# A change to a kernel

A Trainium2 kernel in raw Bass. Each change is traced through the code before it is run; then its result is given, and at the end why.

## The inputs

From the reference program:

~~~python
D_MODEL = 1024
BATCH = 1
SEQ = 512
DEPTH = 1
DEC_BATCH = 8
DEC_SEQ = 4
PAST_LEN = 2048
PAGE_SIZE = 128
HEAD_DIM = 64
NSA_HEADS = 8
NSA_KV_HEADS = 2
NSA_REP = NSA_HEADS // NSA_KV_HEADS
CMP_STRIDE = 16
CMP_BLOCK = 2 * CMP_STRIDE
CMP_HIDDEN = 2 * HEAD_DIM
SEL_BLOCK = 64
SEL_TOPN = 16
NSA_WINDOW = 512
NSA_QBLOCK = 64
DIL_HEADS = 4
DIL_CONFIGS = ((128, 1), (512, 4), (2048, 16))
N_DIL = 3
DIL_QBLOCK = 128
ROPE_THETA = 500000.0
ROPE_DIM = HEAD_DIM // 4
N_GROUPS = 4
EXPERTS_PER_GROUP = 8
N_EXPERTS = N_GROUPS * EXPERTS_PER_GROUP
EXPERT_TOPK = 2
EXPERT_FF = 256
MOE_BLOCK = 128
RMS_EPS = 1e-6
NSA_Q_DIM = NSA_HEADS * HEAD_DIM
NSA_KV_DIM = NSA_KV_HEADS * HEAD_DIM
DIL_DIM = DIL_HEADS * HEAD_DIM
SPLIT_POINTS = (NSA_Q_DIM,
                NSA_Q_DIM + 6 * NSA_KV_DIM,
                NSA_Q_DIM + 6 * NSA_KV_DIM + 3 * NSA_HEADS,
                NSA_Q_DIM + 6 * NSA_KV_DIM + 3 * NSA_HEADS + 3 * N_DIL * DIL_DIM)
~~~

The reference program's inputs, by name, type and shape:

~~~text
x_prompt: float32 [1, 512, 1024]
x_sample: float32 [8, 4, 1024]
cache_nsa_paged: float32 [1, 160, 128, 4, 2, 64]
cache_nsa_win: float32 [1, 8, 512, 2, 2, 64]
cache_dil_w128: float32 [1, 8, 128, 2, 4, 64]
cache_dil_w512: float32 [1, 8, 512, 2, 4, 64]
cache_dil_w2048: float32 [1, 8, 2048, 2, 4, 64]
page_table: int32 [8, 16]
norm_mix: float32 [1, 1024]
w_in: float32 [1, 1024, 5656]
cmp_pe_k: float32 [1, 32, 64]
cmp_w1_k: float32 [1, 2048, 128]
cmp_w2_k: float32 [1, 128, 64]
cmp_pe_v: float32 [1, 32, 64]
cmp_w1_v: float32 [1, 2048, 128]
cmp_w2_v: float32 [1, 128, 64]
w_branch_nsa: float32 [1, 512, 1024]
w_branch_dil: float32 [1, 256, 1024]
w_out: float32 [1, 1024, 1024]
norm_ffn: float32 [1, 1024]
router_grp_w: float32 [1, 1024, 4]
router_grp_b: float32 [1, 4]
router_exp_w: float32 [1, 1024, 32]
router_exp_b: float32 [1, 32]
expert_w_up: float32 [1, 32, 1024, 512]
expert_w_down: float32 [1, 32, 256, 1024]
norm_final: float32 [1024]
~~~

## The kernel

This version passes the check below. Parts that the changes do not touch are left out, as marked.

~~~python
import concourse.bass as bass
from concourse import mybir
from contextlib import ExitStack
import numpy as np
F32, I32, BF16 = mybir.dt.float32, mybir.dt.int32, mybir.dt.bfloat16
ALU, ACT, AX = mybir.AluOpType, mybir.ActivationFunctionType, mybir.AxisListType
P = 128
D = 1024
KD = D // P
TP, BS, SS = 512, 8, 4
TS = BS * SS
T = TP + TS
NT = TP // P
ROWS = [P] * NT + [TS]
# ... lines 15 to 68 left out
    def __init__(self, eng, sem, base=None):
        self.eng, self.sem, self.base, self.n = eng, sem, base, 0
# ... lines 71 to 83 left out
def product_of_parts(pe, out, lhsT, rhs, first, last):
# ... lines 85 to 87 left out
    return pe.matmul(out, a[1], b[0], start=False, stop=last)
def bc(ap, axis, shape):
    return ap.unsqueeze(axis).to_broadcast(shape)
class Program:
# ... lines 92 to 103 left out
    def sem(self, name):
        self.used.append(self.nc.alloc_semaphore(name=name))
        return self.used[-1]
# ... lines 107 to 123 left out
    def norm_and_project(self, rows, gain, s_x, s_gain, hT, hT_rest, hS, w, wu, wr, s_w, beside, tables_loaded):
# ... lines 125 to 128 left out
        with ExitStack() as s:
# ... lines 130 to 138 left out
            s_h = self.sem("mix_h_ready")
            s_tp = self.sem("mix_transposed")
# ... lines 141 to 152 left out
            with nc.Block() as block:
# ... lines 154 to 168 left out
                def _(pe):
# ... lines 170 to 178 left out
                    def transposes(t):
                        n = ROWS[t]
                        pe.wait_ge(s_h, t + 1)
                        if t >= 2:
                            pe.wait_ge(s_hT, 2 * t - 2)
                        for k in range(KD):
                            ins = pe.transpose(turned(t, k // 4)[:, k % 4, :n], rows[:n, t, D + k * P:D + (k + 1) * P], self.ident[:n, :n])
                            if k % 4 == 3:
                                ins.then_inc(s_tp, 1)
# ... lines 188 to 243 left out
                def _(act):
                    def rms(t):
                        n = ROWS[t]
# ... lines 247 to 252 left out
                    def copy_turned(t):
                        for half in range(2):
                            act.wait_ge(s_tp, 2 * t + half + 1)
                            part = slice(4 * half, 4 * half + 4)
                            if t == NT:
                                act.copy(hS[:, part, :], turned(t, half)[:, :, :ROWS[t]])
                            act.copy(hT[:, part, t * P:t * P + ROWS[t]], turned(t, half)[:, :, :ROWS[t]]).then_inc(s_ev, 1)
# ... lines 260 to 276 left out
                def _(dve):
                    link = Link(dve, s_norm)
                    def norm(t):
                        n = ROWS[t]
# ... lines 281 to 283 left out
                        dve.scalar_tensor_tensor(rows[:n, t, D:2 * D], rows[:n, t, 0:D], inv, gain[:n, :], ALU.mult, ALU.mult).then_inc(s_h, 1)
                    def split_hT(t):
                        tok = slice(t * P, t * P + ROWS[t])
                        for half in range(2):
                            part = slice(4 * half, 4 * half + 4)
                            dve.wait_ge(s_ev, 2 * t + half + 1)
                            rest_part(dve, hT_rest[:, part, tok], turned(t, half)[:, :, :ROWS[t]], hT[:, part, tok]).then_inc(s_hT, 1)
# ... lines 291 to 341 left out
    def finish_rows(self, rows, qrot, src, kcT, vc, hT, hT_rest, sg):
# ... lines 343 to 345 left out
        with ExitStack() as s:
# ... lines 347 to 352 left out
            s_tp, s_h, s_g = self.sem("pc_transposed"), self.sem("pc_hidden_summed"), self.sem("pc_gelu_done")
# ... lines 354 to 368 left out
            with nc.Block() as block:
# ... lines 370 to 413 left out
                def _(pe):
# ... lines 415 to 421 left out
                    def hidden(kv):
# ... lines 423 to 426 left out
                        ins.then_inc(s_h, 1)
# ... lines 428 to 431 left out
                    for kv in range(2):
# ... lines 433 to 436 left out
                        ins.then_inc(s_tp, 1)
# ... lines 438 to 453 left out
                def _(act):
# ... lines 455 to 463 left out
                    for t in range(NT + 1):
                        act.copy(qrot[:ROWS[t], t, :], rows[:ROWS[t], t, 0:QD]).then_inc(s_qc, 1)
                    for t in range(NT + 1):
                        g = rows[:ROWS[t], t, C_GATE:C_DIL]
# ... lines 468 to 470 left out
                    act.wait_ge(s_tp, 2)
# ... lines 472 to 474 left out
                    for kv in range(2):
                        act.wait_ge(s_h, kv + 1)
# ... lines 477 to 502 left out
                def _(dve):
# ... lines 504 to 506 left out
                    def rotate_dil(t):
                        rotate(dve, 1, t, t, rows[:ROWS[t], t, C_DIL:C_MRG].rearrange(
# ... lines 509 to 514 left out
                    dve.wait_ge(s_tp, 1)
# ... lines 516 to 529 left out
                def _(pool):
                    for t in range(NT + 1):
                        m = ROWS[t]
# ... lines 533 to 546 left out
    def first_loads(self, rows, gain, w):
# ... lines 548 to 556 left out
        def load_x(sp, t):
            sp.dma_start(rows[:ROWS[t], t, 0:D], self.x_src[t]).then_inc(s_x[t], 16)
# ... lines 559 to 1272 left out
    def sample_dilated(self, oT):
# ... lines 1274 to 1277 left out
        with ExitStack() as s:
# ... lines 1279 to 1300 left out
            s_tp = self.sem("sd_k_transposed")
# ... lines 1302 to 1322 left out
            with self.nc.Block() as block:
                @block.sync
                def _(sp):
                    def next_keys(m, kind):
                        sp.wait_ge(s_tp, 4 * m + 4)
# ... lines 1328 to 1339 left out
                def _(pool):
                    pool.memset(pTz[:, :, :, :], 0.0).then_inc(s_zp, 1)
                    pool.wait_ge(s_tp, 8 * M)
# ... lines 1343 to 1345 left out
                def _(pe):
                    def trans(n):
# ... lines 1348 to 1351 left out
                        for b in range(4):
# ... lines 1353 to 1356 left out
                            ins.then_inc(s_tp, 1)
# ... lines 1358 to 1451 left out
                def copies(eng, copy, which, n):
# ... lines 1453 to 1455 left out
                    for b in (which, which + 2):
                        eng.wait_ge(s_tp, 4 * n + b + 1)
# ... lines 1458 to 1545 left out
    def sample_nsa(self, oT):
# ... lines 1547 to 1557 left out
        for n in range(BS):
            order = [("k", 0), ("v", 0), ("s", 0), ("k", 1), ("v", 1), ("s", 1)]
            if n == BS - 1:
                order = [("k", 0), ("v", 0), ("k", 1), ("v", 1), ("s", 0), ("s", 1)]
            for j, (kind, h) in enumerate(order):
# ... lines 1563 to 1602 left out
        with ExitStack() as s:
# ... lines 1604 to 1636 left out
            s_tp = self.sem("sn_transposed")
# ... lines 1638 to 1656 left out
            with self.nc.Block() as block:
                @block.sync
                def _(sp):
                    last = BS - 1
                    g = 2 * last - 1
                    sp.wait_ge(s_tp, 2 * place["s", last - 1, 1] + 2)
                    sp.wait_ge(s_ar, x_units_to(place["v", last - 1, 1]) + 1)
                    sp.wait_ge(s_v, g + 1)
                    self.load_branch(sp, "nsa")
                    sp.wait_ge(s_mm, products_to(place["v", last, 1]))
                    self.load_branch(sp, "dil")
                    sp.wait_ge(s_mm, products_to(place["s", last, 1]))
                    self.load_gates(sp, 0)
                @block.gpsimd
                def _(pool):
                    for g in range(1, RAW):
                        self.gather_half(pool, g)
                    for g in range(RAW, 2 * BS):
                        n, h = divmod(g - RAW, 2)
                        pool.wait_ge(s_tp, 2 * place["s", n, h] + 2)
# ... lines 1677 to 1683 left out
                def _(pe):
# ... lines 1685 to 1687 left out
                    def transposes(u):
# ... lines 1689 to 1702 left out
                        for bank in range(2):
# ... lines 1704 to 1719 left out
                            ins.then_inc(s_tp, 1)
# ... lines 1721 to 1851 left out
                def free_rows(eng, n):
                    if n >= 4 and n % 2 == 0:
                        eng.wait_ge(s_tp, 2 * place["c", n // 2 - 2, 0] + 2)
# ... lines 1855 to 1860 left out
                def _(act):
                    def copies(u):
                        kind, n, h, _ = units[u]
                        a = tp[2 * (u % 2):2 * (u % 2) + 2]
                        if kind in "kv":
                            x_free(act, u)
                            for bank in range(2):
                                act.wait_ge(s_tp, 2 * u + 1 + bank)
# ... lines 1869 to 1871 left out
                        act.wait_ge(s_tp, 2 * u + 2)
# ... lines 1873 to 1914 left out
                    def ahead_out(f):
                        name, pair = ahead[f]
                        act.wait_ge(s_am, f + 1)
                        if f == 0:
                            g = 2 * BS - 2
                            act.wait_ge(s_tp, 2 * place["s", BS - 1, 0] + 2)
# ... lines 1921 to 1959 left out
                def _(dve):
# ... lines 1961 to 1965 left out
                    def arrange(u):
                        kind, n, h, _ = units[u]
                        if kind in "kv":
                            x, g = x_units_to(u), 2 * n + h
                            dve.wait_ge(self.s_raw[g % RAW], 16 * (g // RAW + 1))
                            if x >= 2:
                                old = [v for v, unit in enumerate(units) if unit[0] in "kv"][x - 2]
                                dve.wait_ge(s_tp, 2 * old + 2)
# ... lines 1974 to 1976 left out
                    def copies(u):
# ... lines 1978 to 1987 left out
                        dve.wait_ge(s_tp, 2 * u + 1)
# ... lines 1989 to 2143 left out
                            normalize_compressed(p)
                            max_of_blocks(p)
                            select_blocks(p)
                            max_of_selected_blocks(p)
                            mask_scores(p, 0, s_nm)
                            mask_scores(p, 1, s_nm)
                        if kind == "c":
                            outputs(n)
                    outputs_out(PAIRS - 2)
                    copies(last_tail)
                    copies(last_tail + 1)
                    outputs(PAIRS - 1)
                    outputs_out(PAIRS - 1)
    def mix_places(self):
        at = -(-self.nc.sbuf_base // 32) * 32
        half = 4 * KD * T
        assert at + half <= self.gates_at
        self.gates.append(self.nc.alloc_sbuf_tensor_at("mx_gates1", [P, 2, KD // 2, T], F32, offset=at))
        return self.nc.alloc_sbuf_tensor_at("mx_products", [P, 2, T], F32, offset=self.gates_at + half)
    def branch_places(self, gates_at):
        slot = 4 * STRIDE // 2 * 4 * KVD
        self.w_br = {"nsa": self.nc.alloc_sbuf_tensor_at("mx_w_nsa", [P, QD // P, D], F32, offset=self.sn_raw_at + slot),
                     "dil": self.nc.alloc_sbuf_tensor_at("mx_w_dil", [P, DD // P, D], F32, offset=self.xT_at)}
        self.branch_chunks = {"nsa": (0, QD // P), "dil": (QD // P, DD // P)}
        self.s_br = {name: self.nc.alloc_semaphore(name=f"mx_branch_w_{name}_loaded") for name in self.w_br}
        self.ahead = self.nc.alloc_sbuf_tensor_at("mx_ahead", [P, 2, KD, AHEAD], F32, offset=self.sn_raw_at + 2 * slot)
        self.gates_at = gates_at
        self.gates = [self.nc.alloc_sbuf_tensor_at("mx_gates0", [P, 2, KD // 2, T], F32, offset=gates_at)]
        self.s_gates = [self.nc.alloc_semaphore(name=f"mx_gates_loaded{h}") for h in range(2)]
    def load_gates(self, sp, h):
        for ab in range(2):
            m0 = ab * KD + h * KD // 2
            sp.dma_start(self.gates[h][:, ab, :, :], self.merge_d[m0:m0 + KD // 2].rearrange("m p t -> p m t")).then_inc(self.s_gates[h], 16)
    def load_branch(self, sp, name):
        sp.dma_start(self.w_br[name][:, :, :], self.i[f"w_branch_{name}"][0].rearrange("(k p) c -> p k c", p=P)).then_inc(self.s_br[name], 16)
    def load_w_up(self, sp, wu, slot, e):
        up = self.i["expert_w_up"][0]
        for u in range(2):
            sp.dma_start(wu[slot][:, u], up[bass.ds(e[u], 1)].rearrange("o (p k) f -> p (o k) f", p=P)).then_inc(self.s_wu[slot], 16)
    def load_w_up_of(self, sp, wu, slot, u, e):
        up = self.i["expert_w_up"][0]
        sp.dma_start(wu[slot][:, u], up[e].rearrange("(p k) f -> p k f", p=P)).then_inc(self.s_wu[slot], 16)
    def load_w_up_half(self, sp, wu, slot, e, half, sem):
        up = self.i["expert_w_up"][0]
        rows = slice(half * KD // 2, (half + 1) * KD // 2)
        for u in range(2):
            sp.dma_start(wu[slot][:, u, rows], up[e[u]].rearrange("(p k) f -> p k f", p=P)[:, rows]).then_inc(sem, 16)
    def load_w_down(self, sp, wd, slot, e):
        down = self.i["expert_w_down"][0]
        for u in range(2):
            sp.dma_start(wd[slot][:, u], down[bass.ds(e[u], 1)].rearrange("o (p c) f -> p (o c) f", p=P)).then_inc(self.s_wd[slot], 16)
    def mix(self, oT, x2, gain, pr, wo_late, wu, wd, h2, lg, ms):
        nc = self.nc
        R = T - AHEAD
        HK = KD // 2
        QT = D // 4
        L = NG + NE
        LAST = 2 * NT
        order = [NT] + list(range(NT))
        with ExitStack() as s:
            mixT = h2T = self.sb(s, "mx_mixT", [P, KD, (NT + 1) * P])
            wo = [self.sb(s, "mx_w_out", [P, KD // 2, D]), wo_late]
            assert nc.sbuf_base <= self.sn_raw_at + 4 * STRIDE // 2 * 4 * KVD
            ps = self.ps(s, "mx_ps", [P, 8, 512])
            logits = ps[:, 3, 0:(NT + 1) * L].rearrange("p (t l) -> p t l", l=L)
            s_p = [self.sem(f"mx_{name}_summed") for name in ("nsa", "dil")]
            s_a = self.sem("mx_ahead_gated")
            s_r = self.sem("mx_rest_gated")
            s_v = self.sem("mx_mixed")
            s_wo = self.sem("mx_w_out_loaded")
            s_x = self.sem("mx_x_loaded")
            s_mt = self.sem("mx_residual_summed")
            s_xr = self.sem("mx_x2_ready")
            s_gain = self.sem("ffn_gain_loaded")
            s_router = self.sem("router_inputs_loaded")
            s_sq, s_rms = self.sem("ffn_squares_summed"), self.sem("ffn_rms_ready")
            s_h = self.sem("ffn_h_ready")
            s_st = self.s_h2 = [self.sem(f"ffn_h_stored{j}") for j in range(3)]
            s_tp = self.sem("ffn_transposed")
            s_ev = [self.sem("ffn_hT_by_dve"), self.sem("ffn_hT_by_act")]
            s_pad = self.sem("ffn_hT_padded")
            s_l = self.sem("rt_logits_summed")
            s_dve = self.sem("ffn_dve_chain")
            self.s_hz = self.sem("ex_h_zeroed")
            self.s_rb = self.sem("rt_ones_and_earlier_cast")
            self.s_wu = [self.sem(f"ex_w_up_loaded{pair}") for pair in range(RING)]
            self.s_wd = [self.sem(f"ex_w_down_loaded{pair}") for pair in range(RING)]
            def turned(i, half):
                return ps[:, 4 + 2 * (i % 2) + half, :].rearrange("p (a r) -> p a r", a=4)
            with nc.Block() as block:
                @block.sync
                def _(sp):
                    for waited in self.uncredited:
                        sp.sem_inc(waited, CREDIT)
                    self.load_gates(sp, 1)
                    w_out = self.i["w_out"][0].rearrange("(k p) c -> p k c", p=P)
                    for half in range(2):
                        sp.dma_start(wo[half][:, :, :], w_out[:, half * HK:(half + 1) * HK, :]).then_inc(s_wo, 16)
                    for t in range(NT + 1):
                        sp.dma_start(x2[:ROWS[t], t, :], self.x_src[t]).then_inc(s_x, 16)
                    sp.dma_start(gain[:, :], self.i["norm_ffn"][0].partition_broadcast(P)).then_inc(s_gain, 16)
                    wr, bias = self.wr, self.router_bias
                    sp.dma_start(wr[:, :, 0:NG], self.i["router_grp_w"][0].rearrange("(k p) g -> p k g", p=P)).then_inc(s_router, 16)
                    sp.dma_start(wr[:, :, NG:NG + NE], self.i["router_exp_w"][0].rearrange("(k p) g -> p k g", p=P)).then_inc(s_router, 16)
                    sp.dma_start(bias[:, 0:NG], self.i["router_grp_b"][0].partition_broadcast(P)).then_inc(s_router, 16)
                    sp.dma_start(bias[:, NG:NG + NE], self.i["router_exp_b"][0].partition_broadcast(P)).then_inc(s_router, 16)
                    sp.dma_start(self.rs[:, :], self.c["route"]).then_inc(s_router, 16)
                    sp.wait_ge(s_v, KD)
                    self.load_w_up(sp, wu, 0, (0, 1))
                    self.load_w_down(sp, wd, 0, (0, 1))
                    self.load_w_down(sp, wd, 1, (2, 3))
                    self.load_w_down(sp, wd, 2, (4, 5))
                    self.load_w_up_of(sp, wu, 1, 1, 3)
# ... lines 2257 to 2262 stand in the diff
                @block.tensor
                def _(pe):
                    for m in range(KD):
                        for p, name in enumerate(("nsa", "dil")):
                            c0, n = self.branch_chunks[name]
                            if m == 0:
                                pe.wait_ge(self.s_br[name], 16)
                            if m >= 4:
                                pe.wait_ge(s_r, m - 3)
                            for c in range(n):
                                ins = pe.matmul(ps[:, 2 * (m % 4) + p, 0:R], self.w_br[name][:, c, m * P:(m + 1) * P],
                                                oT[:, c0 + c, AHEAD:T], start=c == 0, stop=c == n - 1)
                            ins.then_inc(s_p[p], 1)
                    def residual(n):
                        if n >= 3:
                            pe.wait_ge(s_xr, n - 2)
                        for k in range(KD):
                            if n == 0:
                                pe.wait_ge(s_v, k + 1)
                                for j in range(4):
                                    ins = pe.matmul(ps[32 * j:32 * j + 32, 0, 0:QT], mixT[:, k, TP:T],
                                                    wo[k // HK][:, k % HK, j * QT:(j + 1) * QT], start=k == 0, stop=k == KD - 1)
                                continue
                            t, half = divmod(n - 1, 2)
                            ins = pe.matmul(ps[:, n % 3, :], mixT[:, k, t * P:(t + 1) * P],
                                            wo[k // HK][:, k % HK, half * 512:(half + 1) * 512], start=k == 0, stop=k == KD - 1)
                        ins.then_inc(s_mt, 1)
                    def transposes(i):
                        n = ROWS[order[i]]
                        pe.wait_ge(s_h, i + 1)
                        if i >= 2:
                            pe.wait_ge(s_ev[0], i - 1)
                            pe.wait_ge(s_ev[1], i - 1)
                        for k in range(KD):
                            if i == NT and k == HK:
                                pe.wait_ge(s_h, i + 2)
                            ins = pe.transpose(turned(i, k // 4)[:, k % 4, :n], h2[:n, i % 3, k * P:(k + 1) * P], self.ident[:n, :n])
                            if k % 4 == 3:
                                ins.then_inc(s_tp, 1)
                    def router(i):
                        t = order[i]
                        pe.wait_ge(s_ev[0], i + 1)
                        pe.wait_ge(s_ev[1], i + 1)
                        for k in range(KD):
                            ins = pe.matmul(logits[:, t, :], h2T[:, k, t * P:(t + 1) * P], self.wr[:, k, :], start=k == 0, stop=k == KD - 1)
                        return ins
                    pe.wait_ge(s_wo, 32)
                    pe.wait_ge(s_r, KD)
                    residual(0)
                    for t in range(NT):
                        residual(2 * t + 1)
                        if t == NT - 1:
                            residual(2 * t + 2)
                            transposes(t)
                        else:
                            transposes(t)
                            residual(2 * t + 2)
                        if t == 0:
                            pe.wait_ge(s_router, 80)
                            pe.wait_ge(s_pad, 1)
                        router(t)
                    transposes(NT)
                    router(NT).then_inc(s_l, 1)
                @block.gpsimd
                def _(pool):
                    pool.wait_ge(s_v, KD)
# ... lines 2329 to 2338 stand in the diff
                        t = order[i]
                        n = ROWS[t]
                        act.wait_ge(s_xr, 2 * i + 1)
                        if i == 0:
                            act.wait_ge(s_v, KD)
                        else:
                            act.wait_ge(s_sq, i)
                        if i >= 3:
                            act.wait_ge(s_st[i % 3], 16 * (i // 3))
                            act.wait_ge(s_tp, 2 * (i - 3) + 2)
                        act.activation(h2[:n, i % 3, :], x2[:n, t, :], ACT.Square, accum_out=ms[:n, 0, t:t + 1]).then_inc(s_sq, 1)
                        act.wait_ge(s_sq, i + 1)
                        act.activation(ms[:n, 0, t:t + 1], ms[:n, 0, t:t + 1], ACT.Sqrt, bias=self.eps[:n, :],
                                       scale=1.0 / D).then_inc(s_rms, 1)
                    def copy_hT(i):
                        t = order[i]
                        n = ROWS[t]
                        act.wait_ge(s_mt, 1 if t == NT else 2 * t + 3)
                        act.wait_ge(s_tp, 2 * i + 2)
                        act.copy(h2T[:, 4:8, t * P:t * P + n], turned(i, 1)[:, :, :n]).then_inc(s_ev[1], 1)
                    rms(0)
                    for i in range(1, NT):
                        copy_hT(i - 1)
# ... lines 2362 to 2370 stand in the diff
                    link = Link(dve, s_dve)
                    for m in range(KD):
                        if m % HK == 0:
                            dve.wait_ge(self.s_gates[m // HK], 32)
                        if m > 0:
                            dve.wait_ge(s_v, m)
                        gates = self.gates[m // HK][:, :, m % HK, :]
                        dve.tensor_tensor(pr[:, :, 0:AHEAD], self.ahead[:, :, m, :], gates[:, :, 0:AHEAD], ALU.mult).then_inc(s_a, 1)
                        for p in range(2):
                            dve.wait_ge(s_p[p], m + 1)
                        b0 = 2 * (m % 4)
                        dve.tensor_tensor(pr[:, :, AHEAD:T], ps[:, b0:b0 + 2, 0:R], gates[:, :, AHEAD:T], ALU.mult).then_inc(s_r, 1)
                        dve.wait_ge(s_a, m + 1)
                        dve.wait_ge(s_r, m + 1)
                        dve.tensor_tensor(mixT[:, m, 0:T], pr[:, 0, :], pr[:, 1, :], ALU.add).then_inc(s_v, 1)
                    def add(n):
                        dve.wait_ge(s_mt, n + 1)
                        if n == 0:
                            for j in range(4):
                                part = x2[:TS, NT, j * QT:(j + 1) * QT]
                                ins = dve.tensor_tensor(part, ps[32 * j:32 * j + 32, 0, 0:QT], part, ALU.add)
                            ins.then_inc(s_xr, 1)
                            return
                        t, half = divmod(n - 1, 2)
                        part = x2[:, t, half * 512:(half + 1) * 512]
                        dve.tensor_tensor(part, ps[:, n % 3, :], part, ALU.add).then_inc(s_xr, 1)
                    def norm(i):
                        t = order[i]
                        n = ROWS[t]
                        dve.wait_ge(s_rms, i + 1)
                        link(dve.reciprocal(ms[:n, 1, t:t + 1], ms[:n, 0, t:t + 1]))
                        for cols in (slice(0, D // 2), slice(D // 2, D)) if i == NT else (slice(0, D),):
                            dve.scalar_tensor_tensor(h2[:n, i % 3, cols], x2[:n, t, cols], ms[:n, 1, t:t + 1], gain[:n, cols],
                                                     ALU.mult, ALU.mult).then_inc(s_h, 1)
                    def copy_hT(i):
                        t = order[i]
                        n = ROWS[t]
                        dve.wait_ge(s_tp, 2 * i + 1)
                        dve.wait_ge(s_mt, 1 if t == NT else 2 * t + 3)
                        dve.tensor_copy(h2T[:, 0:4, t * P:t * P + n], turned(i, 0)[:, :, :n]).then_inc(s_ev[0], 1)
                    dve.wait_ge(s_x, 16 * (NT + 1))
                    dve.wait_ge(s_gain, 16)
                    add(0)
                    dve.wait_ge(s_v, KD)
                    norm(0)
                    for i in range(1, NT):
                        add(2 * i - 1)
                        copy_hT(i - 1)
                        add(2 * i)
                        norm(i)
                    add(2 * NT - 1)
                    add(2 * NT)
                    copy_hT(NT - 1)
                    norm(NT)
                    copy_hT(NT)
                    dve.wait_ge(s_router, 80)
                    dve.wait_ge(s_l, 1)
                    dve.tensor_tensor(lg[:, :, :], logits, bc(self.router_bias[:, :], 1, [P, NT + 1, L]), ALU.add)
    def expert_semaphores(self):
        self.s_ix = self.lsem("ex_tokens_copied")
        self.s_iy = self.lsem("ex_places_copied")
        self.s_t0 = self.lsem("ex_h_half_transposed")
        self.s_th = [self.lsem(f"ex_h_transposed{q}") for q in range(2)]
        self.s_hd, self.s_ha = self.lsem("ex_hT_by_dve"), self.lsem("ex_hT_by_act")
        self.s_up = [self.lsem(f"ex_up_done{j}") for j in range(RING)]
        self.s_sl = self.lsem("ex_silu_done")
        self.s_ac = self.lsem("ex_act_ready")
        self.s_ta = self.lsem("ex_act_transposed")
        self.s_at = self.lsem("ex_actT_copied")
        self.s_dn = [self.lsem(f"ex_down_done{j}") for j in range(RING)]
        self.s_yd, self.s_ya = self.lsem("ex_y_by_dve"), self.lsem("ex_y_by_act")
    def experts(self, wu, wd, aT, small, lg, x2, yg, wt, blk, turns):
        nc = self.nc
        r = self.r
        B = BLK
        NTT = NT + 1
        N2 = 2 * NTT
        L = NG + NE
        sides = [slice(u * B, (u + 1) * B) for u in range(2)]
        with ExitStack() as s:
            hT = self.sb(s, "ex_hT", [P, 2, KD, P])
            table, hg = self.table, self.ex_h
# ... lines 2453 to 2515 left out
            order = [NT] + list(range(NT))
# ... lines 2517 to 2522 left out
            s_sq, s_r, s_o, s_st = self.sem("fi_squared"), self.sem("fi_rms_ready"), self.sem("fi_out_ready"), self.sem("fi_out_stored")
# ... lines 2524 to 2534 left out
            with nc.Block() as block:
# ... lines 2536 to 2540 left out
                    return eng.value_load(turns[0:1, 0:1], min_val=1, max_val=MAXTURNS - FIXED // 2)
                def load_y(eng, j, m):
                    for q in range(2):
                        eng.wait_ge(s_y[q], 16 * m + 16 * (FIXED // 2) + 16)
                        eng.nop(nofuse=True)
                    for i, t in enumerate(order):
                        eng.dma_start(yg[:ROWS[t], t, j, :], self.y_d[2 * t * P + j:2 * (t * P + ROWS[t]):2, :]).then_inc(s_yl[j][i], 16)
                @block.sync
                def _(sp):
                    def refill_up(pair, e):
                        p, q, k, slot, use = pair
                        sp.wait_ge(s_up[slot], use - 1 + CREDIT)
                        sp.nop(nofuse=True)
                        self.load_w_up(sp, wu, slot, e)
                    def first_refill_up(pair, e):
                        p, q, k, slot, use = pair
                        sp.wait_ge(s_uh, 1)
                        self.load_w_up_half(sp, wu, slot, e, 0, s_wh)
                        sp.wait_ge(s_up[slot], use - 1 + CREDIT)
                        sp.nop(nofuse=True)
                        self.load_w_up_half(sp, wu, slot, e, 1, self.s_wu[slot])
                    def refill_down(pair, e):
                        p, q, k, slot, use = pair
                        sp.wait_ge(s_dn[slot], use - 1 + CREDIT)
                        sp.nop(nofuse=True)
                        self.load_w_down(sp, wd, slot, e)
                    first_refill_up(fixed(RING), (2 * RING, 2 * RING + 1))
                    for p in range(RING + 1, FIXED):
                        refill_up(fixed(p), (2 * p, 2 * p + 1))
                        refill_down(fixed(p - 1), (2 * p - 2, 2 * p - 1))
                    refill_down(fixed(FIXED - 1), (2 * FIXED - 2, 2 * FIXED - 1))
                    m = last_turns(sp)
                    sp.dma_start(gain[:, :], self.i["norm_final"].partition_broadcast(P)).then_inc(s_g, 16)
                    with sp.Fori(0, m) as i:
                        e = [sp.value_load(blk[0:1, bass.ds(2 * FIXED + PER_TURN * i + u, 1)], min_val=0, max_val=NE - 1)
                             for u in range(PER_TURN)]
                        refill_up(counted(i, 0), e[0:2])
                        refill_up(counted(i, 1), e[2:4])
                        refill_down(counted(i, 0), e[0:2])
                        refill_down(counted(i, 1), e[2:4])
                    load_y(sp, 1, m)
                    for i, t in enumerate(order[:NT]):
                        sp.wait_ge(s_o, i + 1)
                        sp.dma_start(y_out[t], x2[:ROWS[t], t, :]).then_inc(s_st, 16)
                    for half in range(2):
                        sp.wait_ge((s_o, s_o2)[half], (NT + 1, 1)[half])
                        sp.dma_start(y_out[NT - 1][:, halves[half]], x2[:, NT - 1, halves[half]]).then_inc(s_st, 16)
                    sp.wait_ge(s_st, 16 * (NT + 2))
                    sp.wait_ge(self.s_moved, 16 * self.n_moved)
                @block.gpsimd
                def _(pool):
                    def gather(pair, tokens):
                        p, q, k, slot, use = pair
                        pool.wait_ge(s_th[q], k + CREDIT)
                        pool.nop(nofuse=True)
                        pool.indirect_dma_start(hg[:, q, :], None, self.h2_d, bass.IndirectOffsetOnAxis(ap=tokens, axis=0),
                                                bounds_check=T - 1, oob_is_err=False).then_inc(s_hg[q], 16)
                    def scatter(pair, rows):
                        p, q, k, slot, use = pair
                        pool.wait_ge(s_ya, p + 1 + CREDIT)
                        pool.nop(nofuse=True)
                        pool.wait_ge(s_yd, p + 1 + CREDIT)
                        pool.nop(nofuse=True)
                        pool.indirect_dma_start(self.y_d, bass.IndirectOffsetOnAxis(ap=rows, axis=0), ys[:, q, :], None,
                                                bounds_check=2 * T - 1, oob_is_err=False).then_inc(s_y[q], 16)
                    def gather_counted(pair):
                        p, q, k, slot, use = pair
                        pool.wait_ge(s_th[q], k + CREDIT)
                        pool.nop(nofuse=True)
                        pool.tensor_copy(ix[:, q, :], table[:, bass.ds(p, 1), :].rearrange("p o x -> p (o x)")).then_inc(s_ix, 1)
                        pool.wait_ge(s_ix, p - FIXED + 1 + CREDIT)
                        pool.nop(nofuse=True)
                        gather(pair, ix[:, q, 0:1])
                    def scatter_counted(pair):
                        p, q, k, slot, use = pair
                        pool.wait_ge(s_y[q], 16 * k + 16)
                        pool.nop(nofuse=True)
                        pool.tensor_copy(iy[:, q, :], table[:, bass.ds(p, 1), :].rearrange("p o x -> p (o x)")).then_inc(s_iy, 1)
                        pool.wait_ge(s_iy, p - FIXED + 3 + CREDIT)
                        pool.nop(nofuse=True)
                        scatter(pair, iy[:, q, 1:2])
                    pool.memset(sums[:, 0:NE // 2], 0.0).then_inc(s_zero, 1)
# ... lines 2623 to 2628 stand in the diff
                    for q in range(2):
                        pool.dma_start(iy[:, q, :], self.c["route"][:, 0:2].bitcast(I32)).then_inc(s_y[q], 16)
                    for p in range(FIXED - 2):
                        scatter(fixed(p), table[:, p, 1:2])
                        if p + 4 < FIXED:
                            gather(fixed(p + 4), table[:, p + 4, 0:1])
                    m = last_turns(pool)
                    pool.wait_ge(s_tab[1], 1)
                    with pool.Fori(0, m) as i:
                        for j in range(2):
                            gather_counted(counted(i, j))
                            scatter_counted((FIXED - 2 + 2 * i + j, j, i + FIXED // 2 - 1, None, None))
                    for j in range(2):
                        scatter_counted((2 * m + FIXED - 2 + j, j, m + FIXED // 2 - 1, None, None))
                    for q in range(2):
                        pool.wait_ge(s_y[q], 16 * m + 16 * (FIXED // 2) + 16)
                        pool.nop(nofuse=True)
                @block.tensor
                def _(pe):
                    def turn_h(pair):
                        p, q, k, slot, use = pair
                        pe.wait_ge(s_hg[q], 16 * k + 16)
                        for half in range(2):
                            pe.wait_ge((s_hd, s_ha)[half], p + CREDIT)
                            pe.nop(nofuse=True)
                            for c in range(4 * half, 4 * half + 4):
                                ins = pe.transpose(tp[:, half, (c % 4) * P:(c % 4 + 1) * P], hg[:, q, c:D:KD], self.ident[:, :])
                            ins.then_inc((s_t0, s_th[q])[half], 1)
                    def up_proj(pair, half_read=None, refilled=None):
                        p, q, k, slot, use = pair
                        pe.wait_ge(s_hd, p + 1 + CREDIT)
                        pe.wait_ge(s_ha, p + 1 + CREDIT)
                        pe.wait_ge(self.s_wu[slot], 32 * use)
                        if refilled is not None:
                            pe.wait_ge(refilled, 32)
                        for c in range(KD):
                            for u, r in enumerate(sides):
                                ins = pe.matmul(up_ps[r, q, :], hT[:, q, c, r], wu[slot][:, u, c, :], start=c == 0, stop=c == KD - 1)
                            if half_read is not None and c == KD // 2 - 1:
                                ins.then_inc(half_read, 1)
                        ins.then_inc(s_up[slot], 1)
                    def turn_act(pair):
                        p, q, k, slot, use = pair
                        pe.wait_ge(s_ac, p + 1 + CREDIT)
                        pe.wait_ge(s_at, p + CREDIT)
                        pe.nop(nofuse=True)
                        for c in range(2):
                            ins = pe.transpose(tq[:, c * P:(c + 1) * P], ac[:, q, c:FF:2], self.ident[:, :])
                        ins.then_inc(s_ta, 1)
                    def down_proj(pair):
                        p, q, k, slot, use = pair
                        pe.wait_ge(s_at, p + 1 + CREDIT)
                        pe.wait_ge(self.s_wd[slot], 32 * use)
                        pe.wait_ge(s_yd, p + CREDIT)
                        pe.wait_ge(s_ya, p + CREDIT)
                        for half in range(2):
                            for c in range(2):
                                for u, r in enumerate(sides):
                                    ins = pe.matmul(dn_ps[r, half, :], aT[:, q, c, r], wd[slot][:, u, c, half * 512:(half + 1) * 512],
                                                    start=c == 0, stop=c == 1)
                        ins.then_inc(s_dn[slot], 1)
                    pe.wait_ge(self.s_rb, 1)
                    pe.wait_ge(s_oh, 1)
                    for t in range(NTT + 1):
                        for u in range(min(t, NTT)):
                            ins = pe.matmul(pp[:, t, :], ones, both[:, u, :], start=u == 0, stop=t == NTT and u == NTT - 1)
                        if t < NTT:
                            ins = pe.matmul(pp[:, t, :], earlier, both[:, t, :], start=t == 0, stop=True)
                    ins.then_inc(s_pp, 1)
                    def tokens_of_blocks(out, words, n_blocks, which):
                        pe.wait_ge(s_id[which], 1)
                        for n in range(2 * NTT):
                            for u in range(2):
                                ins = pe.matmul(out[u * BLK:(u + 1) * BLK, :, :], po[:, n, :], words[:, n, :, u:n_blocks:2],
                                                start=n == 0, stop=n == 2 * NTT - 1)
                        ins.then_inc(s_tb[which], 1)
                    tokens_of_blocks(tb_base, wid, NE, 0)
                    pe.wait_ge(self.s_wu[0], 32)
                    for c in range(5):
                        pe.matmul(up_ps[:, c % 2, :], self.ident[:, :], wu[0][:, c // KD, c % KD, :], start=True, stop=True)
# ... lines 2709 to 2732 left out
                    for i in range(1, NT + 1):
                        for half in range(2):
                            pe.matmul(sums_ps[i - 1][half], self.ident[:, :], x2[:, order[i], halves[half]], start=True, stop=False)
                    for i in range(1, NT + 1):
                        t = order[i]
# ... lines 2738 to 2742 left out
                def _(act):
# ... lines 2744 to 2788 left out
                    def rms(i):
                        t = order[i]
                        n = ROWS[t]
# ... lines 2792 to 2799 left out
                def _(dve):
# ... lines 2801 to 2815 left out
                    def first_of_max(onehot, value, top, cand, order, n):
# ... lines 2817 to 2819 left out
                        link(tt(cand, cand, bc(order, 1, sh), ALU.mult))
# ... lines 2821 to 2910 left out
                    def norm(i):
                        t = order[i]
                        n = ROWS[t]
# ... lines 2914 to 2923 left out
                    n, t = ROWS[NT], NT
# ... lines 2925 to 2931 left out
                    for i in range(1, NT + 1):
                        t = order[i]
# ... lines 2934 to 2942 left out
def shape_constants():
# ... lines 2944 to 2947 left out
    for t in range(NT + 1):
        cs[:ROWS[t], t, 0] = np.cos(ang[t * P:t * P + ROWS[t]])
        cs[:ROWS[t], t, 1] = np.sin(ang[t * P:t * P + ROWS[t]])
# ... lines 2951 to 3019 left out
def decoder_layer(nc, ins, consts, outs):
    with ExitStack() as ctx:
        p = Program(nc, ins, consts, outs, ctx)
        p.merge_d = nc.dram_tensor("merge_gates_scratch", (2 * KD, P, T), F32).ap()
        p.h2_d = nc.dram_tensor("h2_scratch", (T, D), F32).ap()
# ... lines 3025 to 3034 left out
        p.ex_h = p.place_at("ex_h", [P, 2, D])
# ... lines 3036 to 3039 left out
        h2 = p.place_at("h2", [P, 3, D])
# ... lines 3041 to 3121 left out
        with ExitStack() as s:
            p.rs = p.sb(s, "route_constants", [P, R_WIDTH])
            lg = p.sb(s, "rt_logits", [P, NT + 1, NG + NE])
            with ExitStack() as mixed:
# ... lines 3126 to 3134 left out
                p.mix(oT, x2, gain, mixing, w_out, wu, wd, h2, lg, ms)
# ... lines 3136 to 3167 left out
~~~

## The check

Each version is built for the chip and then run in the instruction-level simulator with its race detector on. The run must end, and the outputs must be finite and agree with the reference within bounds. A version can fail by a data race, a semaphore race, a deadlock, NaN or inf, wrong values, a read of memory that it has not written, or a refusal by the build. The simulator fills memory that was never written with NaN and refuses most reads of bytes that still belong to an earlier tile. The race detector takes semaphore waits and drains, with what follows from them, as order. Queue order serves between TensorE's matmuls and transposes, except in the row-tile case below; on another engine it does not order a compute instruction's write after an earlier compute instruction's read, whatever the distance. It also counts as data races, when nothing orders them, two engines on one PSUM bank and 32-partition quadrant, reads included; two matmuls from different row tiles of one tiling mode into one bank and quadrant; and two Pool instructions in which different Q7 cores both read or both write the same 16 partitions, the cores being counted from each operand's start partition. A wait on an engine's compute instruction covers its earlier compute instructions. Most reads of SBUF or PSUM bytes last written under another tensor's name are refused, padding included.

## Change 1, to the kernel above

~~~diff
--- before.py
+++ after.py
@@ -2257,6 +2257,8 @@
                     for i, t in enumerate(order[:NT]):
                         sp.wait_ge(s_h, i + 1)
                         sp.dma_start(self.h2_d[t * P:t * P + ROWS[t], :], h2[:ROWS[t], i % 3, :]).then_inc(s_st[i % 3], 16)
+                    sp.wait_ge(s_h, NT + 2)
+                    sp.dma_start(self.h2_d[order[NT] * P:order[NT] * P + ROWS[order[NT]], :], h2[:ROWS[order[NT]], NT % 3, :]).then_inc(s_st[NT % 3], 16)
                     sp.wait_ge(s_mt, LAST + 1)
                     self.load_w_up_of(sp, wu, 1, 0, 2)
                     self.load_w_up(sp, wu, 2, (4, 5))
@@ -2329,10 +2331,6 @@
                     pool.memset(h2T[:, :, T:(NT + 1) * P], 0.0).then_inc(s_pad, 1)
                     pool.wait_ge(s_router, 80)
                     pool.tensor_copy(self.ones_earlier[:, :], self.rs[:, R_AT["ones"][0]:R_AT["ones"][0] + 2 * P]).then_inc(self.s_rb, 1)
-                    pool.wait_ge(s_tp, 2 * NT + 2)
-                    for j in range(3):
-                        pool.wait_ge(s_st[j], 16 * (NT // 3 + (j <= NT % 3)))
-                    pool.memset(self.ex_h[:, :, :], 0.0).then_inc(self.s_hz, 1)
                 @block.scalar
                 def _(act):
                     def rms(i):
@@ -2362,9 +2360,6 @@
                         rms(i)
                     rms(NT)
                     copy_hT(NT - 1)
-                    last = order[NT]
-                    act.wait_ge(s_h, NT + 2)
-                    act.dma_start(self.h2_d[last * P:last * P + ROWS[last], :], h2[:ROWS[last], NT % 3, :]).then_inc(s_st[NT % 3], 16)
                     copy_hT(NT)
                 @block.vector
                 def _(dve):
@@ -2623,6 +2618,7 @@
                     pool.memset(sums2[:, 0:NE // 2], 0.0).then_inc(s_zero, 1)
                     pool.wait_ge(self.s_hz, 1)
                     h2_stored(pool)
+                    pool.memset(hg[:, :, :], 0.0).then_inc(self.s_hz, 1)
                     pool.wait_ge(s_tab[0], 1)
                     for p in range(4):
                         gather(fixed(p), table[:, p, 0:1])
~~~

### Trace

1. The diff, hunk by hunk.
 - Sync block of `mix`: adds `sp.wait_ge(s_h, NT + 2)` and the store of the last h2 tile, incrementing `s_st[NT % 3]`, before `sp.wait_ge(s_mt, LAST + 1)`.
 - Pool block of `mix`: removes the wait on `s_tp` at 2*NT+2, three waits on `s_st`, and the memset of `self.ex_h` with its increment of `self.s_hz`.
 - Scalar block of `mix`: removes the wait on `s_h` and the same store from the ACT queue.
 - Pool block of `experts`: after `pool.wait_ge(self.s_hz, 1)` and `h2_stored(pool)`, adds `pool.memset(hg[:, :, :], 0.0).then_inc(self.s_hz, 1)`.

2. Constants. TP = 512, P = 128, so NT = 4; ROWS = [128]*4 + [32]; `order` = [4, 0, 1, 2, 3]. `order[NT]` is 3, ROWS[3] = 128, NT % 3 = 1. The moved store writes rows 384 to 511 of `h2_d` from `h2[:128, 1, :]`, the same operands as the removed one. Shapes agree and both ends are DRAM and SBUF, legal on the sync queue.

3. Does the moved store wait for all of its data? `norm(i)` increments `s_h` once for i = 0..3 and twice for i = 4 (two column halves), total 6. NT + 2 = 6, so the wait covers both halves.

4. Does the moved store block anything the vector engine needs? After it, sync waits `s_mt` >= LAST + 1 = 9 and loads expert weights. `s_h` reaching 6 needs `norm(4)`, which follows `add(8)`, `copy_hT(3)` and `s_rms` 5. Those need products, transposes and x loads, all issued earlier on sync, plus `s_router` for `router(0)`, also loaded earlier. The weight loads after the store are used in `experts`; the printed parts of `mix` show no wait on them. No cycle arises here.

5. The `s_st` counts. Stores i = 0..3 go to indexes 0, 1, 2, 0; the fifth goes to 1. Totals are 32, 32, 16. ACT's `rms(4)` waits `s_st[1]` >= 16*(4//3) = 16, which store 1 gives. The fifth store cannot supply that count early, since it waits for `norm(4)`, behind `rms(4)`. That reuse is sound.

6. Who increments `self.s_hz` now? It is made by `self.s_hz = self.sem("ex_h_zeroed")` in `mix`. The printed code increments it at two places only: the removed memset in `mix`, and the new memset in `experts`. Lines 2453 to 2515 and others are left out; the name could in principle occur there, but the original total for `pool.wait_ge(self.s_hz, 1)` was met by the removed line, and nothing printed suggests another producer.

7. Order on the Pool queue in `experts` after the change:
 - `pool.memset(sums2[:, 0:NE // 2], 0.0).then_inc(s_zero, 1)`
 - `pool.wait_ge(self.s_hz, 1)`
 - `h2_stored(pool)`
 - `pool.memset(hg[:, :, :], 0.0).then_inc(self.s_hz, 1)`

 The wait stands ahead of the increment on the same engine. Starting from 0, the Pool sequencer stops at the wait, and the instruction that would raise the count sits behind it in the same in-order stream. Could the semaphore already stand at 1? The removed increment was in `mix`, the earlier block, and `mix` now has none. A `CREDIT` is added only by `for waited in self.uncredited: sp.sem_inc(waited, CREDIT)` in printed code; waits on credited semaphores carry `+ CREDIT`, for example `pool.wait_ge(s_th[q], k + CREDIT)`, while this one asks for a bare 1. `s_hz` comes from `self.sem`, whereas the loop semaphores in `expert_semaphores` come from `self.lsem`. So it stays at 0.

8. What follows from the stall? Pool never reaches `gather(fixed(p), ...)` for p = 0..3, so `s_hg[q]` never gets 16. `turn_h` on the tensor engine waits `pe.wait_ge(s_hg[q], 16 * k + 16)` and stops; `s_up`, `s_dn` and then sync's refills stop as well. No printed line releases the wait.

9. Remaining places. `hg` is `self.ex_h`, and the memset would come after `h2_stored(pool)`, whose body is left out. The removed wait on `s_tp` at 10 kept the zeroing behind the last transposes of h2; `router(NT).then_inc(s_l, 1)` and the block's end lie in between. No access to `hg` by the memset happens, since it is never reached, so no race on it can come first. The ACT queue losing a DMA leaves `copy_hT(3)` then `copy_hT(4)`, whose waits on `s_mt` and `s_tp` are unchanged.

10. Weighing. The moved store closes on `sp.wait_ge(s_h, NT + 2)`. The zeroing does not: its own queue waits for `s_hz` to be 1 before the only printed instruction that raises it. This holds on every schedule, so the expected end is a hang in `experts` with Pool at `pool.wait_ge(self.s_hz, 1)`. The reservation is a producer of `s_hz` in a left-out line.

Verdict before the run: it deadlocks (chance of passing: 3 in 100).

### Result

The version deadlocked.

~~~text
DeadlockException: Deadlock detected!
simulate(): machine quiescent with 24 timeline(s) still parked — deadlock:
  core 0 I-10015: parked on SemWait { wait: SyncWait { sync_type: semaphore, id: 147, ant_name: Some("ex_h_zeroed"), wait_mode: sem_ge_imm, wait_value: Some(1), wait_reg: None }, receive_overhead_ns: 8 }
  core 0 I-10400: parked on SemWait { wait: SyncWait { sync_type: semaphore, id: 168, ant_name: Some("ex_h_gathered0"), wait_mode: sem_ge_imm, wait_value: Some(16), wait_reg: None }, receive_overhead_ns: 12 }
  core 0 I-11272: parked on SemWait { wait: SyncWait { sync_type: semaphore, id: 104, ant_name: Some("ex_h_transposed0"), wait_mode: sem_ge_imm, wait_value: Some(2), wait_reg: None }, receive_overhead_ns: 8 }
  core 0 I-11578: parked on SemWait { wait: SyncWait { sync_type: semaphore, id: 103, ant_name: Some("ex_h_half_transposed"), wait_mode: sem_ge_imm, wait_value: Some(2), wait_reg: None }, receive_overhead_ns: 7 }
[cut]
~~~

## Trying a fix

Step 7 of the trace found it: the message's I-10015 is parked on "ex_h_zeroed" for 1, which only the memset queued behind that Pool wait raises. I-10400, on "ex_h_gathered0" for 16, follows as step 8 says. The repair tried here puts the memset ahead of the wait, still behind `h2_stored(pool)`.

~~~diff
--- before.py
+++ after.py
@@ -2617,7 +2617,7 @@
                     pool.memset(sums[:, 0:NE // 2], 0.0).then_inc(s_zero, 1)
                     pool.memset(sums2[:, 0:NE // 2], 0.0).then_inc(s_zero, 1)
-                    pool.wait_ge(self.s_hz, 1)
                     h2_stored(pool)
                     pool.memset(hg[:, :, :], 0.0).then_inc(self.s_hz, 1)
+                    pool.wait_ge(self.s_hz, 1)
                     pool.wait_ge(s_tab[0], 1)
                     for p in range(4):
~~~

The count of 1 now comes from an instruction ahead of the wait, and the gathers into `hg` stay behind the finished zeroing. The new risk is that the memset now really runs on bytes that likely overlap `h2`: the stores are likely covered by `h2_stored(pool)`, but the last transposes only by the end of the `mix` block, since the wait on `s_tp` is gone. That block end likely orders the engines, so a pass is expected. Chance of passing: 88 in 100.

The patched version passed the check.

The patch cures the fault: the memset runs, its increment meets the wait, and no race was reported on `hg`; the patched version was not run on a chip. Nothing of the change is given up. The try guesses, from left-out lines, that `h2_stored(pool)` covers the stores and that the block end orders the last transposes; the pass agrees with both but tested neither alone. No other printed place shows the slip.

## Why change 1 failed

The rule, from the code and the message: a wait cannot be met by an increment behind it in the same engine's stream. In the kernel before the change, the increment came from Pool's memset of `self.ex_h` in `mix`, an earlier block, so the wait in `experts` could be met. A chip would hang too: the Trainium skill lists an unsatisfiable set of semaphore waits as a cause of hangs. That was not run.

The trace in hindsight. The forecast was right. Steps 6 and 7 decided it, and step 8 predicted the stall at `s_hg`. Step 4 has one false sentence: the products and transposes are issued on the tensor engine, and of what it names only the loads are issued on sync; its finding of no cycle there stands. Recounted: `s_h` totals 6, `s_st` totals 32, 32 and 16, `s_tp` reaches 10. Steps 6 and 10 left open a producer in left-out lines; the message settles that, since the wait for 1 stays parked. Step 9 left open whether the memset would race once reached: in the patched version it runs after `h2_stored(pool)`, and the check reported no race. The trace named no second fault, and the run showed none.

To carry over. When a change moves a semaphore's producer to another place, find every remaining wait on that semaphore and check that none stands ahead of the moved increment on the same engine's stream with no other producer left.
